# A change to a kernel

A Trainium2 kernel in raw Bass. Each change is traced through the code before it is run; then its result is given, and at the end why.

## The inputs

From the reference program:

~~~python
D_MODEL = 1024
BATCH = 1
SEQ = 256
DEPTH = 1
GRID_W = 64
CTX_LEN = 256
N_MIXERS = 2
MIXER_GDN = 0
MIXER_POOL = 1
N_DIRS = 2
GDN_HEADS = 8
GDN_HEAD_DIM = 128
GDN_KEY_DIM = GDN_HEADS * GDN_HEAD_DIM
GDN_VALUE_DIM = GDN_HEADS * GDN_HEAD_DIM
GDN_QKV_DIM = 2 * GDN_KEY_DIM + GDN_VALUE_DIM
GDN_AB_DIM = N_DIRS * 2 * GDN_HEADS
GDN_PROJ_DIM = GDN_QKV_DIM + GDN_VALUE_DIM + GDN_AB_DIM
CONV_W = 5
CHUNK = 64
POOL_WINDOWS = (2, 4, 8, 16)
POOL_GROUPS = len(POOL_WINDOWS)
POOL_GROUP_DIM = D_MODEL // POOL_GROUPS
N_EXPERTS = 16
EC_CAPACITY_FACTOR = 2
D_EXPERT = 2048
N_MOD = 6
RMS_EPS = 1e-6
DEPTH_2 = 2
Q_BLOCK = 128
D_RNN = 1024
N_RNN_BLOCKS = 8
RNN_BLOCK = D_RNN // N_RNN_BLOCKS
CONV_WIDTH = 4
LRU_C = 8.0
N_HEADS = 16
HEAD_DIM = 64
D_ATTN = N_HEADS * HEAD_DIM
D_FF = 2816
EPS = 1e-6
N_BRANCH = 2
OFF_LRU_X = 0
OFF_LRU_G = OFF_LRU_X + D_RNN
OFF_Q = OFF_LRU_G + D_RNN
OFF_K = OFF_Q + D_ATTN
OFF_V = OFF_K + D_ATTN
OFF_F = OFF_V + D_ATTN
def setup_inputs(seed=0):
    out = dict(first_inputs(seed))
    for name, value in second_inputs(seed + 1).items():
        if name != "x":
            out[name + "_2"] = value
    return out
def setup_inputs(seed=0):
    import zlib
    import numpy as np
    out = dict(_drawn_inputs(seed))
    spreads = {}
    factors = {'ctx': 4.091,
     'c_ctx': 8.0,
     'b_mod': 2.801,
     'norm_mix_g': 8.0,
     'norm_ffn_g': 8.0,
     'gdn_o_gain': 8.0,
     'g_ffn1_2': 4.462,
     'g_mix_2': 4.825,
     'b_gate_2': 8.0,
     'conv_b_2': 2.822,
     'b_a_2': 26.841,
     'b_x_2': 8.0,
     'g_q_2': 8.0,
     'g_k_2': 8.0,
     'g_ffn2_2': 5.088}
    for name, (base, spread) in spreads.items():
        noise = np.random.default_rng([zlib.crc32(name.encode()), seed]).standard_normal(out[name].shape)
        drawn = base * np.exp(spread * noise) if base else spread * noise
        out[name] = __import__('jax').numpy.asarray(drawn.astype(out[name].dtype))
    for name, factor in factors.items():
        out[name] = (out[name] * factor).astype(out[name].dtype)
    return out
~~~

## The kernel

This version passes the check below. Parts that the changes do not touch are left out, as marked.

~~~python
import math
from contextlib import ExitStack
import concourse.bass as bass
from concourse import mybir
ALU = mybir.AluOpType
ACT = mybir.ActivationFunctionType
F32 = mybir.dt.float32
AX_X = mybir.AxisListType.X
P = 128
D = 1024
KC = D // P
T = 256
NT = T // P
EPS = 1e-6
HEADS = 8
# ... lines 16 to 31 left out
C_TIE = 3
C_IOTA = 5
C_BD = 6
C_CAUSAL = 7
N_SHARED = 9
# ... lines 37 to 43 stand in the diff
        self.sem = {n: ctx.enter_context(nc.semaphore(f"{stage}_{n}")) for n in per_turn}
        self.made = {n: 0 for n in per_turn}
    def next(self, name):
        self.made[name] += 1
        return self.sem[name]
# ... lines 49 to 53 left out
def retire(nc, one, two, others):
    with nc.Block() as block:
        @block.sync
        def _(sp):
            for s in [*one.sem.values(), *two.sem.values(), *others]:
                sp.sem_clear(s)
class Turns:
    def __init__(self, nc, ctx, stage, per_turn):
        self.per = per_turn
        self.sem = {n: ctx.enter_context(nc.semaphore(f"{stage}_{n}")) for n in per_turn}
        self.made = {n: 0 for n in per_turn}
    def next(self, name):
        self.made[name] += 1
        return self.sem[name]
    def at(self, turn, name, count=None):
        return self.per[name] * turn + (self.per[name] if count is None else count)
# ... lines 70 to 72 left out
def first_block_mixer(nc, env):
    a = env.inputs
    with ExitStack() as ctx:
        def sb(name, shape):
            return ctx.enter_context(nc.sbuf_tensor(name, shape, F32))
        const = env.const
        ident = const[:, C_ID, :]
        ones = const[:, C_ONES, :]
        ring = env.ring
        ps = env.ps
        hT = env.hT
# ... lines 84 to 89 stand in the diff
        coef = sb("mix_coef", [P, 2, KC])
        cact = sb("c_act", [P, KC, 32])
        wab = sb("w_ab", [P, KC, 32])
        alog = sb("a_log_rows", [P, 16])
# ... lines 94 to 111 left out
        A = sb("A_blocks", [P, 2, 16, P])
        xrow = A[:].rearrange("p a u c -> p (a u c)").rearrange("p (n d) -> p n d", n=4)
# ... lines 114 to 121 left out
        space = ring[:, 0:2, :].rearrange("p s n -> p (s n)")
        oT = space[:, 0:2048].rearrange("p (h t) -> p h t", h=HEADS)
        S, W, vs, vn = (space[:, 2048 + 512 * n:2560 + 512 * n].rearrange("p (x c) -> p x c", x=4) for n in range(4))
        Y = space[:, 4096:6144].rearrange("p (u c) -> p u c", u=16)
# ... lines 126 to 142 stand in the diff
        s_mod = ctx.enter_context(nc.semaphore("w_mod_late_loaded"))
        s_w = [ctx.enter_context(nc.semaphore(f"w_head_{n}_loaded")) for n in "qkvz"]
        s_wo = [ctx.enter_context(nc.semaphore(f"w_out_{n}_loaded")) for n in range(2)]
# ... lines 146 to 151 stand in the diff
        pre = Turns(nc, ctx, "mix_pre", {
            "zeroed": 2, "vecT_ps": 1, "vecT": 1, "c_act": 1, "xT_ps": 4, "xT": 4, "xsum": 4, "mean": 1, "std": 1, "rstd": 1, "xn": 4,
            "xnT_ps": 8, "mod_rows": 1, "modT_ps": 1, "modT": 1, "coef": 1, "uT_d": 4, "uT_a": 4,
            "ab_ps": 1, "ab": 1, "abT_ps": 1, "gate_in": 1, "gabs": 1, "gneg": 1, "alog": 1, "glog": 1, "softp": 1, "beta": 1, "grate": 1,
            "gcum_ps": 1, "gcum": 1, "gtail": 1, "gexps": 1})
        hd = Turns(nc, ctx, "head", {
            "k_ps": 1, "qz_ps": 1, "v_ps": 1, "ktap": 1, "qtap": 1, "vtap": 1, "kconv": 1, "qconv": 1, "vconv": 1, "taps": 9,
            "ksilu": 1, "qsilu": 1, "vsilu": 1, "zsilu": 1, "sq": 2, "Tk_ps": 1, "ktok": 1, "ss_ps": 1, "mod_ps": 1, "mod_row": 1,
# ... lines 160 to 166 stand in the diff
        stage = ctx.enter_context(ExitStack())
        block = stage.enter_context(nc.Block())
        PAIRS = HEADS // 2
        CHAINS = [(hh, d) for hh in range(2) for d in range(2)]
# ... lines 171 to 177 left out
        def _(sp):
            for n in (2, 3, 0, 1):
                src = a["ctx"] if n < 2 else a["x"]
                sp.dma_start(xrow[:, n, :], src[0, (n % 2) * P:(n % 2 + 1) * P, :]).then_inc(s_x, 16)
            sp.dma_start(const[:], a["const"][:, 0:N_SHARED, :]).then_inc(s_vec, 16)
# ... lines 183 to 185 left out
            for name, n in rows:
                v = a[name]
                v = v if len(v.shape) == 1 else v.rearrange("a b -> (a b)")
                sp.dma_start(vrow[at:at + n, 0, :], v.rearrange("(n p) -> n p", p=P)).then_inc(s_vec, 16)
                at += n
            assert at == NV1
            sp.dma_start(vrow[0:120, 1, :], a["gdn_conv_w"][0].rearrange("w (n p) -> (w n) p", p=P)).then_inc(s_vec, 16)
# ... lines 193 to 195 left out
            def head_weights(h):
                for j in (1, 0, 3, 2):
# ... lines 198 to 200 left out
                    sp.dma_start(wh[:, :, j, :], w_in[:, :, j * D + h * P:j * D + (h + 1) * P]).then_inc(s_w[j], 16)
            def mod_slab(h):
# ... lines 203 to 205 left out
                sp.dma_start(ring[:, 4, :].rearrange("p (k n) -> p k n", k=KC), w_mod[:, :, n * 512:(n + 1) * 512]).then_inc(s_mod, 16)
            def blocks_in(p):
                sp.wait_ge(hd.sem["A"], hd.at(2 * p + 1, "A"))
                for b in range(4):
# ... lines 210 to 231 stand in the diff
                    sp.dma_start(masks[:], a["const"][:, N_SHARED:, :]).then_inc(s_ab, 16)
                    sp.dma_start(wab[:], w_in[:, :, 4096:4128]).then_inc(s_ab, 16)
                    sp.dma_start(alog[:], a["gdn_a_log"].rearrange("o d h -> o (d h)").to_broadcast((P, 16))).then_inc(s_ab, 16)
                    sp.dma_start(dtb[:], a["gdn_dt_bias"].rearrange("o d h -> o (d h)").to_broadcast((P, 16))).then_inc(s_ab, 16)
            head_weights(0)
            mod_slab(0)
# ... lines 238 to 243 stand in the diff
                    blocks_out((h - 3) // 2)
            sp.wait_ge(hd.sem["v_ps"], HEADS)
            sp.dma_start(ring[:, NR - 1, :].rearrange("p (k n) -> p k n", k=KC), w_out[:, :, 0:512]).then_inc(s_wo[0], 16)
            blocks_in(PAIRS - 1)
# ... lines 248 to 253 stand in the diff
            sp.wait_ge(s_h1, KC // 2)
            env.moe_prefetch(sp, NR - 1, NR)
            sp.wait_ge(s_h1, KC)
            env.moe_prefetch(sp, 0, 1)
            env.moe_prefetch(sp, 3, 4)
        @block.tensor
        def _(pe):
            def got(name, h, n=None):
                pe.wait_ge(hd.sem[name], hd.at(h, name, n))
            def gotp(name, p, n=None):
                pe.wait_ge(pr.sem[name], pr.at(p, name, n))
# ... lines 265 to 272 left out
            pe.wait_ge(s_vec, 16 * 9)
            nc.tensor.transpose(ps[7][:, 0:NV1], vrow[0:NV1, 0, :], const[0:NV1, C_ID, 0:NV1])
            nc.tensor.transpose(ps[7][:, 128:248], vrow[0:120, 1, :], const[0:120, C_ID, 0:120]).then_inc(pre.next("vecT_ps"), 1)
            pe.wait_ge(s_x, 16 * 4)
# ... lines 277 to 302 left out
            def project(out, j, tok0, start=True):
                for k in range(KC):
                    i = nc.tensor.matmul(out, wh[:, k, j, :], uT[:, k, tok0:2 * T], start=(start and k == 0), stop=(k == KC - 1),
                                         skip_group_check=True)
                return i
            def k_projected(h):
                pe.wait_ge(s_w[1], 16 * (h + 1))
# ... lines 310 to 314 left out
            def qz_projected(h):
                pe.wait_ge(s_w[0], 16 * (h + 1))
                pe.wait_ge(s_w[3], 16 * (h + 1))
# ... lines 318 to 328 left out
            def v_projected(h):
                pe.wait_ge(s_w[2], 16 * (h + 1))
# ... lines 331 to 351 left out
            def mod_late(h):
                pe.wait_ge(s_mod, 16 * (h + 1))
# ... lines 354 to 381 left out
            def tail(h):
                v_tokens(h)
                decay_rows(h)
                products(h)
            def head(h, before_tail=None):
                k_projected(h)
                if before_tail is not None:
                    tail(before_tail)
# ... lines 390 to 393 left out
                mod_late(h)
            def rows32(b):
                return slice(32 * b, 32 * b + 32)
            def cols32(b):
# ... lines 398 to 406 stand in the diff
                        for n, (d, src, dst) in enumerate(((0, 1, 0), (0, 3, 2), (1, 0, 1), (1, 2, 3))):
                            u = unit(d, hh, t)
# ... lines 409 to 422 stand in the diff
                        for d, b in ((0, 0), (0, 2), (1, 1), (1, 3)):
                            u = unit(d, hh, t)
                            nc.tensor.matmul(ps[2][rows32(b), at], X[rows32(b), u, cols32(b % 2)], G32[rows32(b), hh * 4 + t, :],
                                             start=True, stop=True, skip_group_check=True)
                        for d, b, dst in ((0, 0, 1), (1, 3, 2)):
                            u = unit(d, hh, t)
                            i = nc.tensor.matmul(ps[1][rows32(dst), at], G32[rows32(b), hh * 4 + t, :], X[rows32(b), u, cols32(b % 2)],
                                                 start=True, stop=True, skip_group_check=True)
# ... lines 431 to 433 left out
                lo, hi = slice(0, 64), slice(64, 128)
# ... lines 435 to 448 left out
            def scan(p):
                hb, par = last_head(p), p % 2
# ... lines 451 to 455 left out
                for c in range(4):
# ... lines 457 to 466 left out
                    for x, (hh, d) in enumerate(CHAINS):
# ... lines 468 to 470 left out
                        nc.tensor.matmul(ps[4 + x][:, 0:P], Y[:, unit(d, hh, t), :], W[:, x, :] if c else bv[:, par, hh, d, t, :],
                                         start=True, stop=True, skip_group_check=True).then_inc(pr.next("vn_ps"), 1)
                    for x, (hh, d) in enumerate(CHAINS):
# ... lines 474 to 478 left out
                        if c < 3:
                            nc.tensor.matmul(ps[4 + x][:, 0:P], ktok[:, par, hh, t, :], vs[:, x, :], start=True, stop=True, skip_group_check=True).then_inc(pr.next("S_ps"), 1)
# ... lines 481 to 494 left out
            pe.wait_ge(s_ab, 16 * 4)
# ... lines 496 to 509 left out
            nc.tensor.matmul(ps[4][:, 64:128], ones, grate[:].rearrange("p d t h -> p (d t h)"), start=False, stop=True, skip_group_check=True).then_inc(pre.next("gcum_ps"), 1)
# ... lines 511 to 530 left out
            pe.wait_ge(pr.sem["oT"], pr.at(PAIRS - 1, "oT"))
            pe.wait_ge(s_wo[0], 16)
            for m in range(KC):
                if m == 4:
                    pe.wait_ge(s_wo[1], 16)
# ... lines 536 to 539 left out
                i.then_inc(s_h1, 1)
        @block.scalar
        def _(act):
            def got(name, h, n=None):
                act.wait_ge(hd.sem[name], hd.at(h, name, n))
            def gotp(name, p, n=None):
                act.wait_ge(pr.sem[name], pr.at(p, name, n))
            act.wait_ge(s_x, 16 * 4)
# ... lines 548 to 553 left out
            act.wait_ge(pre.sem["zeroed"], 1)
            nc.scalar.activation(cact[:, :, 0:2].rearrange("p k c -> p c k"), vec[:, 0:16].rearrange("p (c k) -> p c k", c=2), ACT.Silu).then_inc(pre.next("c_act"), 1)
            act.wait_ge(env.slab_free, EARLY_MOD)
            nc.scalar.activation(ktok[:, 0, 0].rearrange("p t c -> p (t c)"), ps[4][:, :], ACT.Copy).then_inc(pre.next("mod_rows"), 1)
# ... lines 558 to 564 left out
            def tap(h, name, dst, bank, j, n):
                got(name + "_ps" if name != "q" else "qz_ps", h)
                w = 96 + 2 * 24 + j * 8 + h
                nc.scalar.activation(dst, ps[bank][:, 0:n], ACT.Copy, scale=vec[:, w:w + 1]).then_inc(hd.next(name + "tap"), 1)
            def k_begun(h):
                tap(h, "k", kT[:, h // 2 % 2, h % 2, :], 0, 1, 2 * T)
            def head(h, gates=None):
                par, hh = h // 2 % 2, h % 2
# ... lines 573 to 582 left out
                nc.scalar.activation(zs[:, par, hh].rearrange("p t c -> p (t c)"), ps[2][:, T:], ACT.Silu).then_inc(hd.next("zsilu"), 1)
# ... lines 584 to 593 left out
                nc.scalar.activation(ktok[:, par, hh].rearrange("p t c -> p (t c)"), ps[3][:, :], ACT.Copy).then_inc(hd.next("ktok"), 1)
                got("vconv", h)
# ... lines 596 to 599 left out
                nc.scalar.activation(mrow[:], ps[7][:, P:2 * P], ACT.Copy).then_inc(hd.next("mod_row"), 1)
                got("ss_ps", h)
                nc.scalar.activation(length[:, par, hh, :], ps[7][:, 0:6], ACT.Sqrt, bias=env.eps[:, 0:1]).then_inc(hd.next("length"), 1)
            def decays(h):
                for d in range(2):
                    got("arg", h, d + 1)
                    nc.scalar.activation(dec[:, d], dec[:, d], ACT.Exp, scale=-1.0).then_inc(hd.next("dec"), 1)
                got("argT", h)
# ... lines 608 to 613 stand in the diff
                nc.scalar.activation(X[64:96, 8:16, 32:64], ps[1][64:96, 0:256].rearrange("p (u c) -> p u c", u=8), ACT.Copy).then_inc(pr.next("XY32_a"), 1)
                gotp("Y64_ps", p)
                nc.scalar.activation(Y[0:64, 0:8, 64:128], ps[2][0:64, :].rearrange("p (u c) -> p u c", u=8), ACT.Copy).then_inc(pr.next("Y64_a"), 1)
                if p < PAIRS - 1:
                    decays(hb)
                for c in range(4):
                    for x, (hh, d) in enumerate(CHAINS):
                        t = tile_of(d, c)
                        gotp("vn_ps", p, 4 * c + x + 1)
                        if c < 3:
                            nc.scalar.activation(vs[:, x, :], ps[4 + x][:, 0:P], ACT.Copy, scale=gtail[:, 2 * p + hh, d, t:t + 1]).then_inc(pr.next("vs"), 1)
                        if c >= 2:
                            nc.scalar.activation(vn[:, x, :], ps[4 + x][:, 0:P], ACT.Copy).then_inc(pr.next("vn"), 1)
# ... lines 627 to 637 left out
            def outputs(p):
                for hh in range(2):
                    gotp("ogT_ps", p, hh + 1)
                    nc.scalar.activation(oT[:, 2 * p + hh, :], ps[(3, 1)[hh]][:, 0:T], ACT.Copy, scale=vec[:, 88:89]).then_inc(pr.next("oT"), 1)
# ... lines 642 to 651 left out
            nc.scalar.activation(ktok[:, 1, 0, 0, :], ps[5][:, 0:P], ACT.Copy).then_inc(pre.next("ab"), 1)
            act.wait_ge(s_ab, 16 * 4)
# ... lines 654 to 677 left out
        def _(dve):
            def got(name, h, n=None):
                dve.wait_ge(hd.sem[name], hd.at(h, name, n))
            def gotp(name, p, n=None):
                dve.wait_ge(pr.sem[name], pr.at(p, name, n))
# ... lines 683 to 687 left out
            nc.vector.tensor_scalar(stat[:, 2, :], stat[:, 0, :], 1.0 / D, EPS, ALU.mult, ALU.add).then_inc(pre.next("mean"), 1)
# ... lines 689 to 712 left out
            def conv(h, name, raw, bank, j, s):
# ... lines 714 to 716 left out
                for m, tap in enumerate((0, 1, 3, 4)):
                    off = tap - 2
                    lo, hi = max(0, -off), T - max(0, off)
# ... lines 720 to 731 left out
            def unit_cols(h):
                got("length", h)
                par, hh = h // 2 % 2, h % 2
# ... lines 735 to 738 left out
                nc.vector.reciprocal(inv[:, par, hh, :], length[:, par, hh, :]).then_inc(hd.next("cself"), 1)
                got("cself", h, 1)
                nc.vector.tensor_tensor(inv2[:, par, hh, :], inv[:, par, hh, :], inv[:, par, hh, :], ALU.mult).then_inc(hd.next("cself"), 1)
                nc.vector.tensor_tensor(dt(col[:, par, hh, 2, :]), beta[:, h], over_d(inv[:, par, hh, 0:4]), ALU.mult)
                got("cself", h, 2)
                nc.vector.tensor_tensor(dt(col[:, par, hh, 0, :]), beta[:, h], over_d(inv2[:, par, hh, 0:4]), ALU.mult).then_inc(hd.next("cself"), 1)
                got("cself", h, 3)
                nc.vector.tensor_tensor(dt(col[:, par, hh, 1, :]), dt(col[:, par, hh, 0, :]), gexp[:, h], ALU.mult).then_inc(hd.next("cols"), 1)
            def v_rows(h):
                par, hh = h // 2 % 2, h % 2
# ... lines 749 to 763 left out
            def blocks(h):
                par, hh = h // 2 % 2, h % 2
                got("kk_ps", h)
                for d in range(2):
                    got("dec", h, d + 1)
                    for t in range(4):
                        i = nc.vector.scalar_tensor_tensor(A[:, par, unit(d, hh, t), :], ps[3][:, t * P:(t + 1) * P], col[:, par, hh, 0, 4 * d + t:4 * d + t + 1], dec[:, d, t, :], ALU.mult, ALU.mult)
                i.then_inc(hd.next("A"), 1)
                got("kq_ps", h)
                got("decT", h)
                for d in range(2):
                    i = nc.vector.tensor_tensor(att[:, par, hh, d], ps[4][:, 0:T].rearrange("p (t c) -> p t c", t=2), decT[:, d], ALU.mult)
                i.then_inc(hd.next("att"), 1)
                for c in range(2):
                    i = nc.vector.tensor_tensor(modT[:, c, 16 + 4 * h:20 + 4 * h], ps[4][:, T:T + P].rearrange("p (q r) -> p r q", q=4)[:, c, :], vec[:, 32 + 4 * h:36 + 4 * h], ALU.add)
# ... lines 779 to 789 stand in the diff
                nc.vector.tensor_copy(X[32:64, 0:8, 0:32], ps[1][32:64, 0:256].rearrange("p (u c) -> p u c", u=8)).then_inc(pr.next("XY32_d"), 1)
                gotp("G64_ps", p)
                nc.vector.tensor_scalar(G64, ps[0][:, :].rearrange("p (u c) -> p u c", u=8), -1.0, None, ALU.mult).then_inc(pr.next("G64"), 1)
                if p < PAIRS - 1:
                    decay_args(hb)
                gotp("Y64_ps", p)
                nc.vector.tensor_copy(Y[64:128, 8:16, 0:64], ps[2][64:128, :].rearrange("p (u c) -> p u c", u=8)).then_inc(pr.next("Y64_d"), 1)
                if p < PAIRS - 1:
                    blocks(hb)
                for c in range(4):
                    if c > 0:
                        for x, (hh, d) in enumerate(CHAINS):
                            t = tile_of(d, c)
                            gotp("kS_ps", p, 4 * (c - 1) + x + 1)
                            nc.vector.scalar_tensor_tensor(W[:, x, :], ps[4 + x][:, 0:P], col[:, par, hh, 1, 4 * d + t:4 * d + t + 1], bv[:, par, hh, d, t, :], ALU.mult, ALU.subtract).then_inc(pr.next("W"), 1)
# ... lines 805 to 810 left out
                            nc.vector.tensor_copy(S[:, x, :], ps[4 + x][:, 0:P]).then_inc(pr.next("S"), 1)
                        else:
                            nc.vector.scalar_tensor_tensor(S[:, x, :], S[:, x, :], gtexp[:, 2 * p + hh, d, t:t + 1], ps[4 + x][:, 0:P], ALU.mult, ALU.subtract).then_inc(pr.next("S"), 1)
# ... lines 814 to 825 left out
                nc.vector.scalar_tensor_tensor(ostat[:, 1, :].rearrange("p (h t) -> p h t", h=2), ostat[:, 0, :].rearrange("p (h t) -> p h t", h=2), 1.0 / P, inv2[:, par, :, 4:6], ALU.mult, ALU.mult).then_inc(pr.next("omean"), 1)
# ... lines 827 to 829 left out
                nc.vector.scalar_tensor_tensor(ostat[:, 3, :].rearrange("p (h t) -> p h t", h=2), ostat[:, 2, :].rearrange("p (h t) -> p h t", h=2), float(P) ** -0.5, inv[:, par, :, 4:6], ALU.mult, ALU.mult).then_inc(pr.next("orec"), 1)
# ... lines 831 to 836 left out
            dve.wait_ge(s_ab, 16 * 4)
# ... lines 838 to 847 left out
            nc.vector.scalar_tensor_tensor(gl[:], gy[:], 0.0, gl[:], ALU.max, ALU.add).then_inc(pre.next("softp"), 1)
# ... lines 849 to 885 left out
            for m in range(KC):
                dve.wait_ge(s_h1, m // 2 * 2 + 2)
                i = nc.vector.scalar_tensor_tensor(hT[:, m, :], ps[4 + m // 2][:, (m % 2) * T:(m % 2 + 1) * T], modT[:, 0, 16 + m:17 + m], hT[:, m, :], ALU.mult, ALU.add)
            i.then_inc(env.stage_done, 1)
            dve.wait_ge(env.stage_done, 1)
        @block.gpsimd
        def _(pool):
            nc.gpsimd.memset(cact[:], 0.0).then_inc(pre.next("zeroed"), 1)
            pool.wait_ge(env.slab_free, 2)
# ... lines 895 to 918 stand in the diff
                pool.wait_ge(pr.sem["f_low"], pr.at(p, "f_low"))
                nc.gpsimd.tensor_copy(RT, R.rearrange("p i j -> p j i")).then_inc(pr.next("inverses"), 1)
        pre.close(1)
# ... lines 922 to 928 stand in the diff
def slabs_through(kind, j):
    return EARLY_MOD + GATE_UP_DOWN.index((kind, j)) + 1
def expert_slab(env, e, i):
    kind, j = GATE_UP_DOWN[i]
    w = env.inputs[{"g": "moe_w_gate", "u": "moe_w_up", "d": "moe_w_down"}[kind]][0]
    w = w[bass.ds(e, 1)].rearrange("o (k p) n -> p (o k) n", p=P)
    return w[:, j * 4:j * 4 + 4, :] if kind == "d" else w[:, j * 2:j * 2 + 2, :]
# ... lines 936 to 938 left out
def first_block_moe(nc, env):
    a = env.inputs
    with ExitStack() as ctx:
        def sb(name, shape):
            return ctx.enter_context(nc.sbuf_tensor(name, shape, F32))
        const, ring, ps, hT, modT, vec = env.const, env.ring, env.ps, env.hT, env.modT, env.vec
        ident = const[:, C_ID, :]
        ones = const[:, C_ONES, :]
        S = EXPERTS * CAP
# ... lines 948 to 969 left out
        s_wr = ctx.enter_context(nc.semaphore("w_router_loaded"))
        pre = Signals(nc, ctx, "moe_pre", {n: 0 for n in (
            "m_sq", "m_sum_ps", "m_root", "m_self", "m_uT", "logit_ps", "m_max", "m_exp", "m_aff", "utok_ps", "utok_out",
            "rank_rows_ps", "ranks", "picked", "xs_ps", "xs_out", "m_h2", "f_sq", "f_sum_ps", "f_root")})
# ... lines 974 to 1066 left out
        def _(act):
# ... lines 1068 to 1075 left out
            for n in range(4):
                act.wait_ge(pre.sem["utok_ps"], n + 1)
                nc.scalar.activation(utok[:, n // 2, (n % 2) * 512:(n % 2 + 1) * 512], ps[2 + n][:, :], ACT.Copy).then_inc(pre.next("utok_out"), 1)
            with act.Fori(0, EXPERTS) as e:
                act.wait_ge(ex.sem["gpT_ps"], ex.value(e, "gpT_ps", 1))
                nc.scalar.activation(gpT[:], ps[3][:, 256:512], ACT.Copy).then_inc(ex.next("gpT"), 1)
# ... lines 1082 to 1084 left out
                nc.scalar.activation(hidT[:].rearrange("p c s -> p (c s)"), ps[2][:, :], ACT.Copy).then_inc(ex.next("hidT"), 1)
# ... lines 1086 to 1091 left out
        def _(dve):
# ... lines 1093 to 1136 left out
            def choose(e, first):
                xcopy = nc.vector.tensor_copy(xe[:], xsT[:, :, bass.ds(e * CAP, CAP)] if not first else xsT[:, :, 0:CAP])
                for t in range(NT):
                    src = gpick[:, t, bass.ds(e, 1), :] if not first else gpick[:, t, 0:1, :]
# ... lines 1141 to 1191 left out
V_FFN, V_MIX, V_BG, V_CW, V_CB, V_BA, V_BX, V_LAM, V_GQ, V_GK, V_BF, NVL = (0, 96), 8, 16, 32, 64, 72, 80, 88, 104, 105, 106, 107
def layer_slab(env, layer, i):
    name, how, at, n = LAYER_PLAN[i]
# ... lines 1195 to 1203 left out
def second_block(nc, env, out):
    a = env.inputs
    with ExitStack() as ctx:
        def sb(name, shape):
            return ctx.enter_context(nc.sbuf_tensor(name, shape, F32))
        const, ring, ps, hT = env.const, env.ring, env.ps, env.hT
# ... lines 1210 to 1230 left out
        oT = qn
# ... lines 1232 to 1239 left out
        pre = Signals(nc, ctx, "out", {"rows_zero": 0, "lvecs_ps": 0, "lvecs": 0, "outT_ps": 0, "out_rows": 0})
# ... lines 1241 to 1290 left out
        def _(pe):
# ... lines 1292 to 1295 left out
            with pe.Fori(0, LAYERS) as l:
# ... lines 1297 to 1454 left out
                for t in range(NT):
                    i = nc.tensor.matmul(ps[6][:, t * AH:(t + 1) * AH], fg[:, 1, t * P:(t + 1) * P], ident[0:AH, 0:AH], start=(t == 0), stop=True,
                                         skip_group_check=True)
# ... lines 1458 to 1517 left out
        def bank_of_run(l, name, b, first_slab, before=0):
# ... lines 1519 to 1526 left out
        def _(act):
            with act.Fori(0, LAYERS) as l:
# ... lines 1529 to 1570 left out
                for n, (f, s, b) in enumerate(((ACT.Abs, 1.0, 0.0), (ACT.Exp, -1.0, 0.0), (ACT.Ln, 1.0, 1.0))):
                    src = fg[:, 0, :] if n == 0 else fg[:, 1, :]
# ... lines 1573 to 1599 left out
                def rx_out(which):
                    dst, bias, name, dn, s = ((r, V_BA, "ra_ps", "r", S_WA), (ig, V_BX, "ix_ps", "i", S_WX))[which]
# ... lines 1602 to 1670 left out
        def _(dve):
# ... lines 1672 to 1675 left out
            with dve.Fori(0, LAYERS) as l:
# ... lines 1677 to 1744 left out
                for b in range(8):
                    dve.wait_ge(ly.sem["qk_root"], ly.value(l, "qk_root", b + 1))
                    link(nc.vector.reciprocal(rnb[:], rnb[:]))
                    dst, g = (qn, V_GQ) if b < 4 else (kn, V_GK)
                    raw = qn[:, 2 * b:2 * b + 2, :] if b < 2 else two(ps[b % 4][:, :])
                    nc.vector.scalar_tensor_tensor(dst[:, 2 * (b % 4):2 * (b % 4) + 2, :], raw, vl[:, g:g + 1], two(rnb[:]), ALU.mult, ALU.mult).then_inc(ly.next("qk_norm"), 1)
                dve.wait_ge(env.slab_free, through(l, S_F))
                nc.vector.tensor_scalar(fg[:, 0, :], ps[6][0:AH, 0:T], vl[0:AH, V_BF:V_BF + 1], None, ALU.add).then_inc(ly.next("f_in"), 1)
# ... lines 1753 to 1781 left out
                def normed(p):
# ... lines 1783 to 1786 left out
                    nc.vector.tensor_tensor(sx[:, :, P:384], sx[:, :, P:384], m[:, 2, 1, :].unsqueeze(2).to_broadcast((P, 2, 2 * P)), ALU.mult).then_inc(ly.next("p_norm"), 1)
# ... lines 1788 to 1832 left out
                for b in range(4):
                    dve.wait_ge(*bank_of_run(l, "ya_ps", b, S_AO))
                    link(nc.vector.tensor_tensor(gates[:, 8 + 2 * b:10 + 2 * b, :], gates[:, 8 + 2 * b:10 + 2 * b, :], two(ps[4 + b][:, :]), ALU.mult))
                    nc.vector.tensor_tensor(xr[:, 2 * b:2 * b + 2, :], gates[:, 2 * b:2 * b + 2, :], gates[:, 8 + 2 * b:10 + 2 * b, :], ALU.add).then_inc(ly.next("m"), 1)
                for b in range(4):
                    dve.wait_ge(*bank_of_run(l, "wo_ps", b, S_WO))
                    nc.vector.tensor_tensor(hT[:, 2 * b:2 * b + 2, :], two(ps[b][:, :]), hT[:, 2 * b:2 * b + 2, :], ALU.add).then_inc(ly.next("res"), 1)
# ... lines 1840 to 1850 left out
def build(nc, inputs, out, stages="abc", dbg=None):
    env = Env()
    env.inputs = inputs
    with ExitStack() as ctx:
        env.ctx = ctx
        def sb(name, shape):
            return ctx.enter_context(nc.sbuf_tensor(name, shape, F32))
        env.const = sb("const_masks", [P, N_SHARED, P])
        env.ring = sb("slab_ring", [P, NR, SLAB])
# ... lines 1860 to 1863 left out
        env.ps = [ctx.enter_context(nc.psum_tensor(f"bank{i}", [P, 512], F32)) for i in range(8)]
        env.full = [ctx.enter_context(nc.semaphore(f"slot_full{i}")) for i in range(NR)]
        env.slab_free = env.ctx.enter_context(nc.semaphore("slab_free"))
        env.stage_done = env.ctx.enter_context(nc.semaphore("stage_done"))
        def load(eng, slot, src):
            k, n = src.shape[1], src.shape[2]
            eng.dma_start(env.ring[:, slot, 0:k * n].rearrange("p (k n) -> p k n", k=k), src).then_inc(env.full[slot], 16)
# ... lines 1871 to 1881 left out
        if dbg is not None:
            s = env.ctx.enter_context(nc.semaphore("dbg"))
# ... lines 1884 to 1888 left out
def constants():
    import numpy as np
    i = np.arange(P)[:, None]
    j = np.arange(P)[None, :]
    low, up = i > j, i < j
    big = np.float32(3e38) / 4
    out = np.zeros((P, N_CONST, P), np.float32)
# ... lines 1896 to 1899 left out
    out[:, C_BIG] = np.where(low, 0, big)
    out[:, C_BIG + 1] = np.where(up, 0, big)
    out[:, C_NEG] = np.where(i <= j, 0, -big)
    out[:, C_NEG + 1] = np.where(i >= j, 0, -big)
    out[:, C_ONES:C_TIE + 1] = 1
    out[:, C_BD] = i // HD == j // HD
# ... lines 1906 to 1911 stand in the diff
        "g_ffn1_2", "w_up1_2", "w_down1_2", "g_mix_2", "w_in_2", "b_gate_2", "conv_w_2", "conv_b_2", "w_a_2", "b_a_2",
        "w_x_2", "b_x_2", "lam_2", "g_q_2", "g_k_2", "b_forget_2", "w_lru_out_2", "w_attn_out_2", "w_o_2", "g_ffn2_2",
        "w_up2_2", "w_down2_2"]
def kernel(**inputs):
# ... lines 1916 to 1921 left out
    for name in _INS:
        arrays[f"in_{name}"] = _np.ascontiguousarray(inputs[name])
        aps[name] = nc.dram_tensor(f"in_{name}", arrays[f"in_{name}"].shape, _mybir.dt.float32, kind="ExternalInput").ap()
    arrays["in_masks"] = constants()
    aps["const"] = nc.dram_tensor("in_masks", arrays["in_masks"].shape, _mybir.dt.float32, kind="ExternalInput").ap()
# ... lines 1927 to 1930 left out
~~~

## The check

Each version is built for the chip and then run in the instruction-level simulator with its race detector on. The run must end, and the outputs must be finite and agree with the reference within bounds. A version can fail by a data race, a semaphore race, a deadlock, NaN or inf, wrong values, a read of memory that it has not written, or a refusal by the build. The simulator fills memory that was never written with NaN and refuses most reads of bytes that still belong to an earlier tile. The race detector takes semaphore waits and drains, with what follows from them, as order. Queue order serves between TensorE's matmuls and transposes, except in the row-tile case below; on another engine it does not order a compute instruction's write after an earlier compute instruction's read, whatever the distance. It also counts as data races, when nothing orders them, two engines on one PSUM bank and 32-partition quadrant, reads included; two matmuls from different row tiles of one tiling mode into one bank and quadrant; and two Pool instructions in which different Q7 cores both read or both write the same 16 partitions, the cores being counted from each operand's start partition. A wait on an engine's compute instruction covers its earlier compute instructions. Most reads of SBUF or PSUM bytes last written under another tensor's name are refused, padding included.

## Change 1, to the kernel above

~~~diff
--- before.py
+++ after.py
@@ -37,7 +37,8 @@
 C_TRIU, C_TRIL = 9, 10
 C_BIG = 11
 C_NEG = 13
-N_CONST = 15
+C_HALF = 15
+N_CONST = 16
 class Signals:
     def __init__(self, nc, ctx, stage, per_turn):
         self.per = per_turn
@@ -84,6 +85,7 @@
         modT = env.modT
         vec = env.vec
         masks = sb("mixer_masks", [P, N_CONST - N_SHARED, P])
+        half = masks[:, C_HALF - N_SHARED, :]
         vrow = sb("vec_rows", [P, 2, P])
         stat = sb("norm_stats", [P, 3, 4])
         uT = sb("uT", [P, KC, 2 * T])
@@ -126,17 +128,16 @@
         X = space[:, 6144:7168].rearrange("p (u c) -> p u c", u=16)
         o = space[:, 7168:7680].rearrange("p (h t c) -> p h t c", h=2, t=2)
         work = ring[:, 3, :]
-        F = work[0:64, 0:1024].rearrange("p (i j) -> p i j", i=32)
-        R = work[0:64, 1024:2048].rearrange("p (i j) -> p i j", i=32)
-        RT = work[0:64, 2048:3072].rearrange("p (i j) -> p i j", i=32)
-        outer = work[0:64, 3072:3072 + 256]
+        F, R, RT, FT = (work[:, 256 * n:256 * n + 256].rearrange("p (i j) -> p i j", i=16) for n in range(4))
+        outer = work[:, 1024:1088]
+        Xd, Yd, Gd = (work[:, 1088 + 512 * n:1600 + 512 * n].rearrange("p (u c) -> p u c", u=16) for n in range(3))
         G32 = space[:, 2560:2816].rearrange("p (u c) -> p u c", u=8)
         G64 = space[:, 3072:3584].rearrange("p (u c) -> p u c", u=8)
         ostat = sb("o_stats", [P, 4, 4])
         osq = sb("o_squares", [P, P])
         NV1 = 89
         fs_in = nc.dram_tensor("blocks_in", (4, 16, 4, 32, 32), F32, kind="Internal").ap()
-        fs_out = nc.dram_tensor("blocks_out", (4, 2, 64, 1024), F32, kind="Internal").ap()
+        fs_out = nc.dram_tensor("blocks_out", (2, 2, 16, 4, 32, 32), F32, kind="Internal").ap()
         s_vec = ctx.enter_context(nc.semaphore("small_loaded"))
         s_x = ctx.enter_context(nc.semaphore("x_loaded"))
         s_ab = ctx.enter_context(nc.semaphore("ab_loaded"))
@@ -146,6 +147,7 @@
         s_fsw = ctx.enter_context(nc.semaphore("blocks_written"))
         s_fsr = ctx.enter_context(nc.semaphore("blocks_read"))
         s_inw = ctx.enter_context(nc.semaphore("inverses_written"))
+        s_clr = ctx.enter_context(nc.semaphore("blocks_out_cleared"))
         s_xl = ctx.enter_context(nc.semaphore("x_blocks_loaded"))
         s_yl = ctx.enter_context(nc.semaphore("y_blocks_loaded"))
         s_h1 = ctx.enter_context(nc.semaphore("y_ps"))
@@ -160,7 +162,7 @@
             "length": 1, "cself": 3, "cols": 1, "Tv_ps": 1, "bv": 1, "kk_ps": 1, "kq_ps": 1, "rows_ps": 1,
             "arg": 2, "argT": 1, "dec": 2, "decT": 1, "A": 1, "att": 1, "modT": 1})
         pr = Turns(nc, ctx, "pair", {
-            "fs": 62, "inverses": 1, "f_low": 2, "r_zero": 1,
+            "fs": 30, "inverses": 1, "f_low": 3, "r_zero": 1, "G16_ps": 1, "G16_own": 2, "G16": 2, "XY16_ps": 1, "XY16_a": 1, "XY16_d": 1,
             "G32_ps": 1, "G32": 1, "XY32_ps": 1, "XY32_a": 1, "XY32_d": 1, "G64_ps": 1, "G64": 1, "Y64_ps": 1, "Y64_a": 1, "Y64_d": 1,
             "kS_ps": 12, "W": 12, "vn_ps": 16, "vs": 12, "vn": 8, "S_ps": 12, "S": 12, "oq": 2, "oqb": 2, "o_ps": 2, "o": 2, "osum": 4, "omean": 1, "oroot": 1,
             "orec": 2, "og": 2, "ogT_ps": 2, "oT": 2})
@@ -210,22 +212,33 @@
                     sp.dma_start(fs_in[p].rearrange("u b i j -> b i u j")[b], A[32 * b:32 * b + 32, p % 2, :, 32 * b:32 * b + 32]).then_inc(s_fsw, 16)
                 sp.wait_ge(s_fsw, 64 * (p + 1))
                 if p > 0:
-                    sp.wait_ge(s_inw, 32 * p)
-                low = fs_in[p].rearrange("u b i j -> (u b) (i j)")
-                sp.dma_start(F[0:32].rearrange("p i j -> p (i j)"), low[0:32, :]).then_inc(s_fsr, 16)
-                sp.dma_start(RT[32:64].rearrange("p i j -> p (i j)"), low[32:64, :]).then_inc(s_fsr, 16)
+                    sp.wait_ge(pr.sem["inverses"], pr.at(p - 1, "inverses"))
+                low = fs_in[p].rearrange("u b i j -> (u b) i j")
+                for d, dst in ((1, FT), (0, F)):
+                    for s in range(2):
+                        at = 64 * s + 32 * d
+                        sp.dma_start(dst[at:at + 32], low[32 * d:32 * d + 32, 16 * s:16 * s + 16, 16 * s:16 * s + 16]).then_inc(s_fsr, 16)
             def blocks_out(p):
                 sp.wait_ge(pr.sem["inverses"], pr.at(p, "inverses"))
-                sp.dma_start(fs_out[p, 0], R.rearrange("p i j -> p (i j)")).then_inc(s_inw, 16)
-                sp.dma_start(fs_out[p, 1], RT.rearrange("p i j -> p (i j)")).then_inc(s_inw, 16)
-                sp.wait_ge(s_inw, 32 * (p + 1))
+                if p == 0:
+                    sp.wait_ge(s_clr, 16)
                 if p > 0:
-                    sp.wait_ge(pr.sem["vn_ps"], pr.at(p - 1, "vn_ps"))
-                for d in range(2):
+                    sp.wait_ge(s_xl, 64 * p)
+                    sp.wait_ge(s_yl, 64 * p)
+                for v in range(2):
+                    to = fs_out[p % 2, v].rearrange("u b i j -> (u b) i j")
+                    for d in range(2):
+                        for s in range(2):
+                            at = 64 * s + 32 * d
+                            sp.dma_start(to[32 * d:32 * d + 32, 16 * s:16 * s + 16, 16 * s:16 * s + 16], (R if v == d else RT)[at:at + 32]).then_inc(s_inw, 16)
+                if p > 0:
+                    sp.wait_ge(pr.sem["XY16_ps"], pr.at(p - 1, "XY16_ps"))
+                    sp.wait_ge(pr.sem["XY16_a"], pr.at(p - 1, "XY16_a"))
+                    sp.wait_ge(pr.sem["XY16_d"], pr.at(p - 1, "XY16_d"))
+                sp.wait_ge(s_inw, 128 * (p + 1))
+                for v, dst, s_in in ((1, Yd, s_yl), (0, Xd, s_xl)):
                     for b in range(4):
-                        src = [fs_out[p, v, 32 * d:32 * d + 32].rearrange("(u b) (i j) -> b i u j", b=4, i=32)[b] for v in (d, 1 - d)]
-                        sp.dma_start(X[32 * b:32 * b + 32, 8 * d:8 * d + 8, (b % 2) * 32:(b % 2) * 32 + 32], src[0]).then_inc(s_xl, 16)
-                        sp.dma_start(Y[32 * b:32 * b + 32, 8 * d:8 * d + 8, 32 * b:32 * b + 32], src[1]).then_inc(s_yl, 16)
+                        sp.dma_start(dst[32 * b:32 * b + 32], fs_out[p % 2, v].rearrange("u b i j -> b i u j")[b]).then_inc(s_in, 16)
             for n in range(EARLY_MOD):
                 env.load(sp, n, w_mod[:, :, n * 512:(n + 1) * 512])
                 if n == 1:
@@ -238,6 +251,9 @@
             for h in range(1, HEADS):
                 head_weights(h)
                 mod_slab(h)
+                if h == 1:
+                    sp.wait_ge(pre.sem["zeroed"], 2)
+                    sp.dma_start(fs_out.rearrange("a v (u x) b i j -> (a v u) (x b i j)", x=1).rearrange("q (z n) -> (q z) n", z=2), Y.rearrange("p u c -> p (u c)")).then_inc(s_clr, 16)
                 if h % 2 == 0:
                     blocks_in(h // 2 - 1)
                 elif h >= 3:
@@ -248,6 +264,7 @@
             sp.wait_ge(hd.sem["mod_ps"], HEADS)
             env.moe_prefetch(sp, 4, 5)
             blocks_out(PAIRS - 1)
+            sp.wait_ge(pr.sem["XY16_ps"], pr.at(PAIRS - 1, "XY16_ps"))
             sp.dma_start(ring[:, 3, :].rearrange("p (k n) -> p k n", k=KC), w_out[:, :, 512:1024]).then_inc(s_wo[1], 16)
             sp.wait_ge(pr.sem["oT"], pr.at(PAIRS - 1, "oT"))
             env.moe_prefetch(sp, 1, 3)
@@ -398,9 +415,33 @@
                 return slice(32 * b, 32 * b + 32)
             def levels(p):
                 hb, par = last_head(p), p % 2
-                pe.wait_ge(s_xl, 128 * (p + 1))
-                pe.wait_ge(s_yl, 128 * (p + 1))
                 got("kconv", hb)
+                pe.wait_ge(s_yl, 64 * (p + 1))
+                for u in range(16):
+                    for b in range(4):
+                        i = nc.tensor.matmul(ps[0][rows32(b), 32 * u:32 * u + 32], A[rows32(b), par, u, cols32(b)], Yd[rows32(b), u, :],
+                                             start=True, stop=True, skip_group_check=True)
+                i.then_inc(pr.next("G16_ps"), 1)
+                if p < PAIRS - 1:
+                    tail(hb)
+                pe.wait_ge(s_xl, 64 * (p + 1))
+                if p == PAIRS - 1:
+                    gotp("oT", p - 1)
+                got("zsilu", hb)
+                got("qconv", hb)
+                got("vconv", hb)
+                for d in range(2):
+                    gotp("G16", p, d + 1)
+                    for u in range(8 * d, 8 * d + 8):
+                        for b in range(4):
+                            nc.tensor.matmul(ps[2][rows32(b), 32 * u:32 * u + 32], Xd[rows32(b), u, :], Gd[rows32(b), u, :],
+                                             start=True, stop=True, skip_group_check=True)
+                        for b in (0, 1, 2) if d == 0 else (1, 2, 3):
+                            i = nc.tensor.matmul(ps[1][rows32(b), 32 * u:32 * u + 32], Gd[rows32(b), u, :], Xd[rows32(b), u, :],
+                                                 start=True, stop=True, skip_group_check=True)
+                i.then_inc(pr.next("XY16_ps"), 1)
+                gotp("XY16_a", p)
+                gotp("XY16_d", p)
                 for hh in range(2):
                     for t in range(4):
                         at = slice((hh * 4 + t) * 32, (hh * 4 + t + 1) * 32)
@@ -409,14 +450,7 @@
                             i = nc.tensor.matmul(ps[0][rows32(dst), at], A[rows32(src), par, u, cols32(dst)], Y[rows32(src), u, cols32(src)],
                                                  start=True, stop=True, skip_group_check=True)
                 i.then_inc(pr.next("G32_ps"), 1)
-                if p < PAIRS - 1:
-                    tail(hb)
                 gotp("G32", p)
-                if p == PAIRS - 1:
-                    gotp("oT", p - 1)
-                got("zsilu", hb)
-                got("qconv", hb)
-                got("vconv", hb)
                 for hh in range(2):
                     for t in range(4):
                         at = slice((hh * 4 + t) * 32, (hh * 4 + t + 1) * 32)
@@ -608,6 +642,12 @@
                 nc.scalar.activation(decT[:], decT[:], ACT.Exp).then_inc(hd.next("decT"), 1)
             def pair(p):
                 hb, par = last_head(p), p % 2
+                gotp("XY16_ps", p)
+                if p:
+                    gotp("vn_ps", p - 1)
+                for b in range(4):
+                    i = nc.scalar.activation(Y[32 * b:32 * b + 32, :, 32 * b:32 * b + 32], ps[2][32 * b:32 * b + 32, :].rearrange("p (u c) -> p u c", u=16), ACT.Copy)
+                i.then_inc(pr.next("XY16_a"), 1)
                 gotp("XY32_ps", p)
                 for b in (0, 2):
                     nc.scalar.activation(Y[32 * b:32 * b + 32, 0:8, 32 * b + 32:32 * b + 64], ps[2][32 * b:32 * b + 32, 0:256].rearrange("p (u c) -> p u c", u=8), ACT.Copy)
@@ -779,11 +819,23 @@
                 i.then_inc(hd.next("modT"), 1)
             def pair(p):
                 hb, par = last_head(p), p % 2
-                gotp("G32_ps", p)
-                nc.vector.tensor_scalar(G32, ps[0][:, 0:256].rearrange("p (u c) -> p u c", u=8), -1.0, None, ALU.mult).then_inc(pr.next("G32"), 1)
+                gotp("G16_ps", p)
+                for d in range(2):
+                    g = Gd[:, 8 * d:8 * d + 8, :]
+                    nc.vector.tensor_tensor(g, ps[0][:, 256 * d:256 * d + 256].rearrange("p (u c) -> p u c", u=8), half[:, 32 * d:32 * d + 32].unsqueeze(1).to_broadcast((P, 8, 32)), ALU.mult).then_inc(pr.next("G16_own"), 1)
+                for d in range(2):
+                    g = Gd[:, 8 * d:8 * d + 8, :]
+                    gotp("G16_own", p, d + 1)
+                    nc.vector.tensor_tensor(g, g, half[:, 64:96].unsqueeze(1).to_broadcast((P, 8, 32)), ALU.add).then_inc(pr.next("G16"), 1)
                 if p < PAIRS - 1:
                     unit_cols(hb)
                     v_rows(hb)
+                gotp("XY16_ps", p)
+                for b, lo, hi in ((0, 0, 8), (1, 0, 16), (2, 0, 16), (3, 8, 16)):
+                    i = nc.vector.tensor_copy(X[32 * b:32 * b + 32, lo:hi, b % 2 * 32:b % 2 * 32 + 32], ps[1][32 * b:32 * b + 32, 32 * lo:32 * hi].rearrange("p (u c) -> p u c", u=hi - lo))
+                i.then_inc(pr.next("XY16_d"), 1)
+                gotp("G32_ps", p)
+                nc.vector.tensor_scalar(G32, ps[0][:, 0:256].rearrange("p (u c) -> p u c", u=8), -1.0, None, ALU.mult).then_inc(pr.next("G32"), 1)
                 gotp("XY32_ps", p)
                 for b in (1, 3):
                     nc.vector.tensor_copy(Y[32 * b:32 * b + 32, 8:16, 32 * b - 32:32 * b], ps[2][32 * b:32 * b + 32, 0:256].rearrange("p (u c) -> p u c", u=8))
@@ -895,24 +947,26 @@
             nc.gpsimd.memset(Y, 0.0)
             nc.gpsimd.memset(X, 0.0).then_inc(pre.next("zeroed"), 1)
             for p in range(PAIRS):
-                pool.wait_ge(s_fsr, 32 * (p + 1))
+                pool.wait_ge(s_fsr, 64 * (p + 1))
                 pool.wait_ge(pre.sem["zeroed"], 2)
                 if p:
-                    pool.wait_ge(s_inw, 32 * p)
+                    pool.wait_ge(s_inw, 128 * p)
                 flat = R.rearrange("p i j -> p (i j)")
                 nc.gpsimd.memset(flat, 0.0).then_inc(pr.next("r_zero"), 1)
                 pool.wait_ge(pr.sem["r_zero"], pr.at(p, "r_zero"))
-                nc.gpsimd.tensor_copy(F[32:64], RT[32:64].rearrange("p i j -> p j i")).then_inc(pr.next("f_low"), 1)
-                pool.wait_ge(pr.sem["f_low"], pr.at(p, "f_low", 1))
-                nc.gpsimd.memset(flat[:, 0:1024:33], 1.0).then_inc(pr.next("fs"), 1)
-                for j in range(31):
-                    m, n = 31 - j, j + 1
+                for s in range(2):
+                    at = 64 * s + 32
+                    nc.gpsimd.tensor_copy(F[at:at + 32], FT[at:at + 32].rearrange("p i j -> p j i")).then_inc(pr.next("f_low"), 1)
+                    pool.wait_ge(pr.sem["f_low"], pr.at(p, "f_low", s + 1))
+                nc.gpsimd.memset(flat[:, 0:256:17], 1.0).then_inc(pr.next("fs"), 1)
+                for j in range(15):
+                    m, n = 15 - j, j + 1
                     pool.wait_ge(pr.sem["fs"], pr.at(p, "fs", 2 * j + 1))
                     t = outer[:, 0:m * n].rearrange("p (m n) -> p m n", m=m)
-                    nc.gpsimd.tensor_tensor(t, F[:, j + 1:, j:j + 1].to_broadcast((64, m, n)), R[:, j:j + 1, 0:n].to_broadcast((64, m, n)), ALU.mult).then_inc(pr.next("fs"), 1)
+                    nc.gpsimd.tensor_tensor(t, F[:, j + 1:, j:j + 1].to_broadcast((P, m, n)), R[:, j:j + 1, 0:n].to_broadcast((P, m, n)), ALU.mult).then_inc(pr.next("fs"), 1)
                     pool.wait_ge(pr.sem["fs"], pr.at(p, "fs", 2 * j + 2))
                     i = nc.gpsimd.tensor_tensor(R[:, j + 1:, 0:n], R[:, j + 1:, 0:n], t, ALU.subtract)
-                    if j < 30:
+                    if j < 14:
                         i.then_inc(pr.next("fs"), 1)
                     else:
                         i.then_inc(pr.next("f_low"), 1)
@@ -922,7 +976,7 @@
         hd.close(HEADS)
         pr.close(PAIRS)
         stage.close()
-        retire(nc, pre, hd, [*pr.sem.values(), s_vec, s_x, s_ab, s_mod, *s_w, *s_wo, s_fsw, s_fsr, s_inw, s_xl, s_yl, s_h1])
+        retire(nc, pre, hd, [*pr.sem.values(), s_vec, s_x, s_ab, s_mod, *s_w, *s_wo, s_fsw, s_fsr, s_inw, s_xl, s_yl, s_clr, s_h1])
 GATE_UP_DOWN = (("g", 0), ("u", 0), ("g", 1), ("u", 1), ("g", 2), ("u", 2), ("g", 3), ("u", 3),
                 ("d", 0), ("d", 1), ("d", 2), ("d", 3))
 EXPERT_SLABS = len(GATE_UP_DOWN)
@@ -1906,6 +1960,9 @@
     out[:, C_CAUSAL + 1] = np.where(i >= j, 0, -big)
     out[:, C_TIE + 1] = low
     out[:, C_IOTA] = j
+    out[:, C_HALF, 0:32] = np.where((i % 32 < 16) & (j[:, 0:32] >= 16), -1, 0)
+    out[:, C_HALF, 32:64] = np.where((i % 32 >= 16) & (j[:, 0:32] < 16), -1, 0)
+    out[:, C_HALF, 64:96] = i % 32 == j[:, 0:32]
     return out
 _INS = ["x", "c", "ctx", "c_ctx", "w_mod", "b_mod", "norm_mix_g", "norm_ffn_g", "gdn_w_in", "gdn_conv_w", "gdn_a_log",
         "gdn_dt_bias", "gdn_o_gain", "gdn_w_out", "moe_w_router", "moe_w_gate", "moe_w_up", "moe_w_down", "final_g",
~~~

### Trace

1. Hunks in order.
- `C_HALF = 15`, `N_CONST = 16`: `masks` grows to 7 planes, and `half` is plane 6.
- Slot 3 (`work`) is re-cut: F, R, RT, FT at 0..1024, `outer` 1024..1088, Xd 1088, Yd 1600, Gd 2112..2624.
- `fs_out` becomes (2,2,16,4,32,32); `s_clr` is new; `pr` gets six new names and new counts for `fs` and `f_low`.
- SP: `blocks_in` loads 16x16 halves, `blocks_out` writes halves and loads Xd/Yd, a clear runs at h == 1, and a wait precedes the `w_out` load to slot 3.
- PE: G16 into bank 0, XY16 into banks 2 and 1, `tail` moved up.
- ACT copies bank 2 to Y; DVE makes Gd and copies bank 1 to X.
- Pool solves 16x16 on 128 partitions; `retire` and `constants` follow.

2. Constants. `constants()` allocates `N_CONST` planes, and the load `a["const"][:, N_SHARED:, :]` brings 7 planes, so index 15-9 = 6 fits. `half` is read by DVE only after `dve.wait_ge(s_ab, 16 * 4)`. SBUF growth is 512 bytes per partition; the rest lies in the ring.

3. Pool counts. `fs`: one diagonal memset, 15 outers and 14 subtracts make 30. At j=0 the waits are 1 and 2, at j=7 15 and 16, at j=14 29 and 30. `f_low`: two copies plus the last subtract make 3. `outer` peaks at m*n = 8*8 = 64, its exact width. The diagonal step 17 over 256 gives 16 elements.

4. Could Q7 cores conflict? The copies start at partitions 32 and 96, so by the operand-start count core 0 serves 32..47, while the whole-height ops give these to core 2. The Trainium skill's GPSIMD page says consecutive Pool instructions are no barrier between cores. `r_zero` is waited before the first copy, `f_low` s+1 after each copy, `fs` before each outer, and full `f_low` before the RT copy. The next pair starts behind `s_inw >= 128 * p`, which SP issues only after `inverses`. Every boundary carries a wait.

5. `blocks_in`. Four DMAs give 64 on `s_fsr`, matching `64 * (p + 1)`. d=1 goes to FT[32:64] and FT[96:128], d=0 to F[0:32] and F[64:96]; Pool fills F's remaining rows. FT rows 0..31 and 64..95 are never read. Overwriting F and FT waits for `inverses` of p-1, a later Pool instruction than their reads.

6. `blocks_out`. Eight writes give 128 per pair on `s_inw`; four loads give 64 on each of `s_xl` and `s_yl`. For p=2, buffer 0 is rewritten after `s_xl >= 128`, so pair 0's reads have ended. R and RT are rewritten by Pool only after `s_inw >= 128 * p`. Loads reach Xd/Yd after `XY16_ps` of p-1, which covers G16 as well.

7. Does a load read DRAM never written, namely the off-diagonal 16x16 quarters? The clear covers 64 rows of 4096, split in two: [128, 2048], equal to Y's 16*128 columns and to 262144 elements. Y is zero by `zeroed` 2, waited by SP. Both halves of `fs_out` are cleared, and blocks_out(0) waits `s_clr` 16 before its writes. ACT's first Y write follows `XY16_ps`, which follows `s_yl`, hence `s_clr`; the clear's read of Y is ordered too.

8. Algebra. R holds T for d=0 and its transpose for d=1; `(R if v == d else RT)` puts T in v=0 (Xd) and its transpose in v=1 (Yd). G16 gives out[m,n] = (Td A)[n,m]. For d=0 the mask keeps m<16, n>=16, which is T22·A21 transposed, negated; identity is added. Then Xd^T·Gd = T transposed (Y) and Gd^T·Xd = T (X). d=1 uses m>=16, n<16: T11·A12, correct for upper blocks.

9. X coverage. Bank 1 holds b 0..2 for u<8 and b 1..3 for u>=8; the DVE copies are b0 0:8, b1 and b2 0:16, b3 8:16. These match exactly. The printed XY32 readers use (0,0), (0,2), (1,1), (1,3), all covered. The 64-level reads are left out; the printed X off-diagonal writes serve b 0,1 for d=0 and b 2,3 for d=1. Does Y keep old data? ACT writes all four diagonal blocks for all 16 units.

10. PE tiles. Each G16 and XY16 matmul reads row block b and writes quadrant b, so no two row tiles meet there. G32 crosses tiles in bank 0, and XY32 in bank 1; between them PE has waited `G16`, and `XY16_a`/`XY16_d`, which follow `G16_ps` and `XY16_ps`. Queue order alone is not relied on.

11. Bank readers. DVE reads bank 0 after `G16_ps`; PE rewrites it at G32 after both `G16` increments, which follow the reads. Banks 2 and 1 are read after `XY16_ps`, and XY32 waits for both readers. `zsilu`, `qconv`, `vconv` and the last pair's `oT` moved ahead of XY16, the first writer of banks 1 and 2. The bank of `v_tokens` is left out; `tail` keeps its place between a bank-0 level and the first bank-1/2 write.

12. Gd. The in-place add waits `G16_own` d+1. PE reading units 0..7 does not touch DVE's units 8..15. At the next pair `G16_ps` covers the earlier Gd reads by PE. Both SBUF inputs of the add start at partition 0. X's rewrite follows `XY16_ps`, and Y's also `vn_ps`, behind all PE reads of p-1.

13. Deadlock? PE: G16, tail, XY16, wait `XY16_a`/`_d`, G32. DVE: `G16`, `unit_cols`, `v_rows` (needing tail), XY16 copy, then G32. ACT's first wait is `XY16_ps`. No engine waits on something behind its own block. SP's `XY16_ps` of p-1 is earlier than the `vn_ps` it replaced. SP's final `XY16_ps` wait comes after all loads that pair needs, `w_out` half 0 included.

14. Slot 3 reuse: the `w_out` load follows `s_inw` 512 (R, RT read), `inverses` (Pool done) and last `XY16_ps` (Xd, Yd, Gd read). `s_clr` is in `retire`. Seven more semaphores leave the printed stage under the 256 on the core, of which some are reserved.

15. Forecast: every traced suspicion closed. The riskiest new access is the load of `fs_out` quarters that no inverse write covers; the `s_clr` clear with `sp.wait_ge(s_clr, 16)` closes it. Residual doubt is in left-out bank use around `tail` and in the size-1 rearrange. The version should pass.

Verdict before the run: it passes the check (chance of passing: 84 in 100).

### Result

The version passed the check. It also gave the right result on a Trainium2 chip.

## Why change 1 passed

A near version failed with a data race:

~~~text
RaceCondition: Single-core race (core 0)
WRITE(slab_ring) without proper synchronization with prior op WRITE(slab_ring) that updates y_blocks_loaded to 208, but this WRITE only waited on y_blocks_loaded >= 192. Both are SDMA packets (numbered per (queue, engine) ring, over the whole run, in the order their producers registered them): prior is packets on HWDGE queue of SP (qSPDynamicHW) engines 0,1,2,3,4,5,6,7,8,9,10,11,12,13,14,15 (#152 on engine 0); current is packets on HWDGE queue of SP (qSPDynamicHW) engines 0,1,2,3,4,5,6,7,8,9,10,11,12,13,14,15 (#160 on engine 0): the two DMAs spray these bytes over their engines differently (or [cut]
[cut]
~~~

From that version to this one:

~~~diff
--- before.py
+++ after.py
@@ -265,4 +265,5 @@
             env.moe_prefetch(sp, 4, 5)
             blocks_out(PAIRS - 1)
+            sp.wait_ge(pr.sem["XY16_ps"], pr.at(PAIRS - 1, "XY16_ps"))
             sp.dma_start(ring[:, 3, :].rearrange("p (k n) -> p k n", k=KC), w_out[:, :, 512:1024]).then_inc(s_wo[1], 16)
             sp.wait_ge(pr.sem["oT"], pr.at(PAIRS - 1, "oT"))
~~~

The tightest place is slot 3 at the end. `work = ring[:, 3, :]` now also holds Xd and Yd, which `blocks_out(PAIRS - 1)` fills by DMA. The next DMA on that queue loads `w_out[:, :, 512:1024]` into `ring[:, 3, :]`.

For the last pair the loads bring `s_yl` (`y_blocks_loaded`) from 192 to 256. `blocks_out(3)` itself waits only `sp.wait_ge(s_yl, 64 * p)`, which is 192. The near version stopped there: a slab_ring write raising `y_blocks_loaded` to 208 is the first Yd load of pair 3, and a later slab_ring write had waited only for 192. The current packet is likely the `w_out` load, since the only differing line stands directly before it.

The line `sp.wait_ge(pr.sem["XY16_ps"], pr.at(PAIRS - 1, "XY16_ps"))` closes it. PE gives that increment after waiting `s_yl` and `s_xl` at `64 * (p + 1)` = 256 and after the `G16` waits, so the loads have landed and Xd, Yd and Gd have been read.

The rule is the Trainium skill's DMA page: two DMAs on one queue are not ordered; the completion semaphore orders them. Before the change the blocks went straight into X and Y, outside slot 3, and the wait on `s_inw` covered the R and RT reads.

The trace in hindsight. The forecast was right. Step 14 decided it, naming the slot 3 reuse and the `XY16_ps` wait; step 13 also placed that wait after the loads. Step 15 instead ranked the uncleared `fs_out` quarters as riskiest; the near run shows slot 3 failing once its wait is gone, while no run without the clear is shown. Step 14's "Seven more semaphores" holds: six new `pr` names plus `s_clr` are seven. Steps 9 and 11 rested on left-out lines for the 64-level reads and for the bank of `v_tokens`; the pass settles both for the checker, and the chip gave the right result.

To carry over. When a DMA-filled scratch buffer is moved into a ring slot that a later DMA on the same queue reloads, check that the reload waits for the full count of the last fill and for its last reader, not only for the earlier users of the slot.
